# A change to a kernel

A Trainium2 kernel in Tile. Each change is traced through the code before it is run; then its result is given, and at the end why.

## The inputs

From the reference program:

~~~python
D_MODEL = 1024
BATCH = 1
SEQ = 512
DEPTH = 1
MIX_WIDTH = 512
FOX_HEAD_DIM = 64
FOX_HEADS = MIX_WIDTH // FOX_HEAD_DIM
FOX_BLOCK = 128
HGRN_KEY_DIM = 64
HGRN_HEADS = MIX_WIDTH // HGRN_KEY_DIM
HGRN_VAL_DIM = MIX_WIDTH // HGRN_HEADS
HGRN_CHUNK = 64
RWKV_HEAD_DIM = 64
RWKV_HEADS = MIX_WIDTH // RWKV_HEAD_DIM
RWKV_DECAY_RANK = 64
RWKV_ICLR_RANK = 64
RWKV_VRES_RANK = 32
RWKV_GATE_RANK = 128
RWKV_LN_EPS = 64e-5
N_BRANCH = 3
D_FF = 2816
CONV_WIDTH = 3
NORM_EPS = 1e-6
MASK_VALUE = -1e30
LOG_FLOOR = 1e-30
FOX_SIZES = (MIX_WIDTH, MIX_WIDTH, MIX_WIDTH, FOX_HEADS)
HGRN_SIZES = (MIX_WIDTH, MIX_WIDTH, MIX_WIDTH, MIX_WIDTH)
RWKV_SIZES = (MIX_WIDTH, MIX_WIDTH, MIX_WIDTH, RWKV_DECAY_RANK, RWKV_ICLR_RANK, RWKV_GATE_RANK)
GATE_SIZES = (D_MODEL, D_MODEL, D_MODEL)
GROUP_SIZES = (sum(FOX_SIZES), sum(HGRN_SIZES), sum(RWKV_SIZES), sum(GATE_SIZES))
N_IN = sum(GROUP_SIZES)
kernel_name = 'hybrid_fox_hgrn2_rwkv7_block'
_first_inputs = setup_inputs
~~~

The reference program's inputs, by name, type and shape:

~~~text
x: float32 [1, 512, 1024]
c: float32 [1, 1024]
w_ada: float32 [1, 1024, 6144]
b_ada: float32 [1, 6144]
norm1_g: float32 [1, 1024]
norm2_g: float32 [1, 1024]
w_in: float32 [1, 1024, 8456]
fox_b_f: float32 [1, 8]
fox_q_gain: float32 [1, 64]
fox_k_gain: float32 [1, 64]
hgrn_lb: float32 [1, 512]
hgrn_o_gain: float32 [1, 64]
rwkv_mu: float32 [1, 1792]
rwkv_w0: float32 [1, 512]
rwkv_w2: float32 [1, 64, 512]
rwkv_a0: float32 [1, 512]
rwkv_a2: float32 [1, 64, 512]
rwkv_g2: float32 [1, 128, 512]
rwkv_k_k: float32 [1, 512]
rwkv_k_a: float32 [1, 512]
rwkv_r_k: float32 [1, 8, 64]
rwkv_ln_w: float32 [1, 512]
rwkv_ln_b: float32 [1, 512]
rwkv_vres_down: float32 [0, 1024, 32]
rwkv_vres_mu: float32 [0, 32]
rwkv_v0: float32 [0, 512]
rwkv_v2: float32 [0, 32, 512]
w_branch: float32 [1, 3, 512, 1024]
w_out: float32 [1, 1024, 1024]
w_up: float32 [1, 1024, 5632]
conv_w: float32 [1, 3, 5632]
conv_b: float32 [1, 5632]
w_down: float32 [1, 2816, 1024]
~~~

## The kernel

This version passes the check below. Parts that the changes do not touch are left out, as marked.

~~~python
import math
from contextlib import ExitStack
import concourse.bass as bass
import concourse.tile as tile
from concourse import mybir
from concourse._compat import with_exitstack
F32 = mybir.dt.float32
F32R = mybir.dt.float32r
I32 = mybir.dt.int32
AF = mybir.ActivationFunctionType
ALU = mybir.AluOpType
AX = mybir.AxisListType
PSUM = bass.MemoryType.PSUM
DRAM = bass.MemoryType.DRAM
D, S, W, DFF = 1024, 512, 512, 2816
FOX0, HG0, RW0, GA0 = 0, 1544, 3592, 5384
EXPM = math.exp(-0.5)
CONST_COLS = [("ident", 128), ("sel", 128), ("gmask0", 128), ("gmask1", 128), ("tri", 128), ("bones", 128),
              ("hind", 2), ("id64", 64), ("sel8", 8), ("i16", 256), ("causal", 512)]
CONST_OFF, _o = {}, 0
for _n, _w in CONST_COLS:
    CONST_OFF[_n] = (_o, _o + _w)
    _o += _w
NCONST = _o
EARLY = 256
LEVELS = (1, 2, 4, 8, 16, 32)
ROWS = [("b_ada", 48), ("norm1_g", 8), ("norm2_g", 8), ("rwkv_mu", 14), ("rwkv_w0", 4), ("rwkv_a0", 4),
# ... lines 28 to 33 left out
NROWS = _o
@with_exitstack
def block_kernel(ctx: ExitStack, tc: tile.TileContext, I, out, dbg=None, upto=99):
    nc = tc.nc
    sync, v, s, g, pe = nc.sync, nc.vector, nc.scalar, nc.gpsimd, nc.tensor
    P = 128
    cp = ctx.enter_context(tc.tile_pool(name="c", bufs=1))
    hp = ctx.enter_context(tc.tile_pool(name="h", bufs=1))
    wp = ctx.enter_context(tc.tile_pool(name="w", bufs=3))
    bp = ctx.enter_context(tc.tile_pool(name="b", bufs=1))
    dp = ctx.enter_context(tc.tile_pool(name="d", bufs=1, space=DRAM))
    psm = ctx.enter_context(tc.tile_pool(name="psm", bufs=3, space=PSUM))
    psb = ctx.enter_context(tc.tile_pool(name="psb", bufs=5, space=PSUM))
    NP2 = 57
    WB = (4, 8, 8)
    LO_POOL = 3
    ADAB = 4
    MORDER = (1, 0, 2)
    cnt = [0]
    def nm(n):
        cnt[0] += 1
        return f"{n}_{cnt[0]}"
    def T2(n, shape=(P, 512), dt=F32):
        return bp.tile(list(shape), dt, tag="p2", bufs=NP2, name=nm(n))
    def small(n, shape, bufs=2):
        return bp.tile(list(shape), F32, tag="sm_" + n, bufs=bufs, name=nm(n))
    clk = [0.0]
    def mm(o, lhsT, rhs, start=True, stop=True):
        n = rhs.free_size() if hasattr(rhs, "free_size") else math.prod(rhs.shape[1:])
        if rhs.dtype == F32R:
            clk[0] += n / 2400
        else:
            half = (0.5 if lhsT.shape[0] <= 64 else 1.0) * (0.25 if math.prod(lhsT.shape[1:]) <= 32 else 1.0)
            clk[0] += half * max(0.17, n / 600)
        pe.matmul(o, lhsT=lhsT, rhs=rhs, start=start, stop=stop)
    def transpose(o, i, idn):
        clk[0] += 0.11 if i.shape[0] > 64 else 0.07
        pe.transpose(o, i, idn)
    avail = {}
    def need(*keys):
        for k in keys:
            while k not in avail:
                yield None
        t = max(avail[k][0] for k in keys) - clk[0]
        if t > 0:
            yield t
        return [avail[k][1] for k in keys]
    def post(key, val, lat=0.0):
        avail[key] = (clk[0] + lat, val)
    def run(streams):
        live = [[gen, 0.0, False] for gen in streams]
        while live:
            done = False
            for st in live:
                if st[1] > clk[0] + 1e-9:
                    continue
                c0, n0 = clk[0], len(avail)
                try:
                    lat = next(st[0])
                except StopIteration:
                    live.remove(st)
                    done = True
                    break
                if lat is None:
                    continue
                st[1] = clk[0] + lat
                done = True
                break
            if not done:
                later = [st[1] for st in live if st[1] > clk[0] + 1e-9]
                assert later, "streams wait for each other"
                clk[0] = min(later)
    def PSM():
        return psm.tile([P, 512], F32, tag="mm", name=nm("mm"))
    def PSB():
        return psb.tile([P, 512], F32, tag="br", name=nm("br"))
    def dump(name, ap_sb, ap_dram):
        if dbg is not None and name in dbg:
            sync.dma_start(ap_dram(dbg[name]), ap_sb)
    def bc(ap, axis, shape):
        return ap.unsqueeze(axis).broadcast_to(list(shape))
    def as3(t, b):
        return t.rearrange("p (a b) -> p a b", b=b)
    con = cp.tile([P, NCONST], F32, name="con")
    lmask = cp.tile([P, 6, 64], I32, name="lmask")
    sync.dma_start(con[:, 0:EARLY], I["consts"][:, 0:EARLY])
    def K(n):
        a, b = CONST_OFF[n]
        return con[:, a:b]
    ident = K("ident")
    rows = cp.tile([P, 128], F32, name="rows")
# ... lines 125 to 127 left out
        src = I[n]
# ... lines 129 to 140 left out
    cols = cp.tile([P, 128], F32, name="cols")
    v.tensor_copy(cols, ps0[:, :128])
    def C(n, j=0, k=1):
        o = ROW_OFF[n] + j
        return cols[:, o:o + k]
    neghalf = cp.tile([P, 64], F32, name="neghalf")
# ... lines 147 to 150 left out
    cs = small("cs", [P, 8])
    v.tensor_tensor(out=cs, in0=sig_c, in1=C("c", 0, 8), op=ALU.mult)
    cb = cp.tile([P, 8, 32], F32, name="cb")
    v.tensor_copy(cb, bc(cs, 2, [P, 8, 32]))
    modc = cp.tile([P, 48], F32, name="modc")
    def ada_load(j):
        raws = []
        for k in range(8):
            raw = wp.tile([P, 512], F32, tag="ada", bufs=ADAB, name=nm("ada"))
            sync.dma_start(raw, I["w_ada"][0, k * P:(k + 1) * P, j * 512:(j + 1) * 512])
            raws.append(raw)
        return raws
    def ada_mm(raws, ps):
        for k in range(8):
            q = k % 4
            mm(ps[32 * q:32 * q + 32, :], cb[:, k, :], raws[k], k < 4, k >= 4)
            yield 0.0
    def ada_cols(j, part):
        ps = PSB()
        for q in range(4):
            mm(ps[:, q:q + 1], part[:, q * P:(q + 1) * P], K("sel")[:, 0:1])
        v.tensor_tensor(out=modc[:, 4 * j:4 * j + 4], in0=ps[:, 0:4], in1=C("b_ada", 4 * j, 4), op=ALU.add)
    def ada_first(j):
        ps = PSB()
        for _ in ada_mm(ada_load(j), ps):
            pass
        part = T2("adap")
        v.tensor_copy(part, ps)
        ada_cols(j, part)
    ada_first(2)
    ada_first(0)
    for tt in range(4):
        for hf in range(2):
# ... lines 184 to 188 left out
    tri = K("tri")
    def rstd_of(ss, n, eps, dst, w):
        g.tensor_scalar(out=dst, in0=ss, scalar1=1.0 / n, scalar2=eps, op0=ALU.mult, op1=ALU.add)
        g.tensor_tensor(out=dst, in0=dst, in1=neghalf[:, :w], op=ALU.pow)
    hhi = hp.tile([P, 8, 512], F32R, tag="hhi", name="hhi")
    hlo = hp.tile([P, 8, 512], F32R, tag="hlo", name="hlo")
    def norm_transposed(xsrc, gname, sc_j, sh_j, hi, lo):
        sc = small("scg", [P, 8])
        v.scalar_tensor_tensor(out=sc, in0=modc[:, sc_j:sc_j + 8], scalar=1.0, in1=C(gname, 0, 8),
                               op0=ALU.add, op1=ALU.mult)
        xn = []
        for tt in range(4):
# ... lines 201 to 225 left out
    def split(raw, shape, leng):
        hi = wp.tile(list(shape), F32R, tag="whi", bufs=WB[1], name=nm("whi"))
        lo = wp.tile(list(shape), F32R, tag="wlo", bufs=WB[2], name=nm("wlo"))
        s.activation(hi, raw, AF.Copy)
        (g if leng == "g" else v).tensor_tensor(out=lo, in0=raw, in1=hi.bitcast(F32), op=ALU.subtract)
        return hi, lo
    def load(src, r0, nr, c0, ncol):
        nld[0] += 1
        sh = [P, nr // P, ncol]
        raw = wp.tile(sh, F32, tag="raw", bufs=WB[0], name=nm("raw"))
        sync.dma_start(raw, src[r0:r0 + nr, c0:c0 + ncol].rearrange("(k p) n -> p k n", p=P))
        return split(raw, sh, "g" if nld[0] % LO_POOL == 0 else "v")
    def load8(src, c0):
        out_ = []
        for hf in range(2):
            hi, lo = load(src, hf * 512, 512, c0, P)
            out_ += [(hi[:, k, :], lo[:, k, :]) for k in range(4)]
        return out_
    def mm3(ps, lh, ll, rh, rl, first, last):
        mm(ps, lh, rh, first, False)
        mm(ps, lh, rl, False, False)
        mm(ps, ll, rh, False, last)
    w_in = I["w_in"][0]
    HS = [slice(0, 64), slice(64, 128)]
    def chunk_tokens(src, dst, lat=0.0):
        for ch in range(2):
            ps = PSB()
            for cl in range(4):
                c = ch * 4 + cl
                transpose(ps[0:64, cl * P:(cl + 1) * P], src[:, c * 64:(c + 1) * 64], ident)
            pv = ps[0:64].rearrange("p (c e b) -> p c e b", e=2, b=64)
            for hh in range(2):
                for d in dst:
                    s.activation(d(hh, ch), pv[:, :, hh, :], AF.Copy)
            yield lat
    def head_rstd(pss, n, eps, dst):
        v.tensor_scalar(out=dst, in0=pss, scalar1=1.0 / n, scalar2=eps, op0=ALU.mult, op1=ALU.add)
        g.tensor_tensor(out=dst, in0=dst, in1=neghalf[:, :dst.shape[-1]], op=ALU.pow)
    def head_spread(rn):
        rnx = T2("rnx")
        v.tensor_copy(as3(rnx, 64), bc(rn, 2, [P, 8, 64]))
        return rnx
    def head_bcast(rnx):
        psr = PSB()
        for tt in range(4):
            transpose(psr[:, tt * P:(tt + 1) * P], rnx[:, tt * P:(tt + 1) * P], ident)
        return psr
    def head_ss(sq):
        pss = PSB()
        for tt in range(4):
            mm(pss[:, 2 * tt:2 * tt + 2], sq[:, tt * P:(tt + 1) * P], K("hind"))
        return pss[:, 0:8]
# ... lines 278 to 287 left out
    v.tensor_scalar(out=omlb, in0=lb, scalar1=-1.0, scalar2=1.0, op0=ALU.mult, op1=ALU.add)
    def split_y(y):
        hi, lo = T2("yhi", dt=F32R), T2("ylo", dt=F32R)
        s.activation(hi, y, AF.Copy)
        g.tensor_tensor(out=lo, in0=y, in1=hi.bitcast(F32), op=ALU.subtract)
        return hi, lo
    def hgrn(gi):
        sig, q = yield from need(("hf", gi), ("hq", gi))
        gate = T2("gate")
# ... lines 297 to 300 left out
        kb = T2("kt")
        v.tensor_scalar(out=kb, in0=gate, scalar1=-1.0, scalar2=1.0, op0=ALU.mult, op1=ALU.add)
        pr = T2("pr")
# ... lines 304 to 310 left out
        for hh in range(2):
            v.tensor_copy(dg[HS[hh], :], pdv[:, :, hh])
        a = T2("A", [P, 8, 64])
        g.tensor_tensor(out=a, in0=bc(K("id64"), 1, [P, 8, 64]), in1=bc(dg, 2, [P, 8, 64]), op=ALU.mult)
# ... lines 315 to 335 left out
        V = T2("V", [P, 8, 64])
        kt = T2("ktok", [P, 8, 64])
        for src, dst in ((vi, V), (kb, kt)):
            yield from chunk_tokens(src, [lambda hh, ch: dst[HS[hh], ch * 4:ch * 4 + 4, :]])
        yield 1.2
        ps = PSB()
        for c in range(7):
            for hh in range(2):
                mm(ps[HS[hh], c * 64:(c + 1) * 64], kt[HS[hh], c, :], V[HS[hh], c, :])
        mt = T2("M", [P, 8, 64])
# ... lines 346 to 350 left out
        ps = PSB()
# ... lines 352 to 368 left out
        ps = PSB()
# ... lines 370 to 374 left out
        yield 0.8
        dump("yh", y, lambda d: d[gi * P:(gi + 1) * P, :])
        post(("y", 1, gi), split_y(y), 2.0)
    def hgrn_evac(n, gi, ps):
        if n == "hf":
            t = T2("sig")
            s.activation(t, ps, AF.Sigmoid)
        elif n == "hi":
            t = T2("vi")
            s.activation(t, ps, AF.Copy)
        else:
            t, sg = T2(n), T2("sg")
            s.activation(sg, ps, AF.Sigmoid)
            if n == "hq":
                v.tensor_tensor(out=t, in0=ps, in1=sg, op=ALU.mult)
            else:
                v.scalar_tensor_tensor(out=t, in0=ps, scalar=C("hgrn_o_gain"), in1=sg, op0=ALU.mult, op1=ALU.mult)
        post((n, gi), t, 1.5)
    ncum = dp.tile([2, 8, 512], F32, name="ncum")
# ... lines 394 to 398 left out
    def fox_decay():
        ps = PSB()
        for ip, part in enumerate((hhi, hlo)):
            for k in range(8):
                q = k % 4
                mm(ps[32 * q:32 * q + 32, :], wf[:, k, :], part[:, k, :].bitcast(F32), ip == 0 and k < 4,
                   ip == 1 and k >= 4)
        fp = T2("fp")
        s.activation(fp, ps, AF.Copy)
        yield 1.0
        ps = PSB()
        mm(ps[0:8, :], K("sel8"), fp)
        z = T2("z", [8, 512])
        v.tensor_scalar(out=z, in0=ps[0:8, :], scalar1=C("fox_b_f")[0:8, :], scalar2=0.0, op0=ALU.add, op1=ALU.add)
        nz = T2("nz", [8, 512])
        v.scalar_tensor_tensor(out=nz, in0=z, scalar=-1.0, in1=z, op0=ALU.mult, op1=ALU.min)
        yield 1.5
        s.activation(nz, nz, AF.Exp)
        s.activation(nz, nz, AF.Ln, bias=1.0)
        yield 2.0
        v.scalar_tensor_tensor(out=z, in0=z, scalar=0.0, in1=nz, op0=ALU.min, op1=ALU.subtract)
        one = T2("one", [8, 512])
        g.memset(one, 1.0)
        nc_ = [T2("ncum", [8, 512]) for _ in range(2)]
        v.tensor_tensor_scan(out=nc_[0], data0=one, data1=z, initial=0.0, op0=ALU.mult, op1=ALU.add)
        v.tensor_scalar(out=nc_[1], in0=nc_[0], scalar1=-1.0, scalar2=0.0, op0=ALU.mult, op1=ALU.add)
        for i in range(2):
            sync.dma_start(ncum[i], nc_[i])
        yield 0.0
    def fox_evac(n, gi, ps):
        raw = T2(n)
        s.activation(raw, ps, AF.Copy)
        if n == "fv":
            post((n, gi), raw, 1.0)
            return
        sq = T2("qsq")
        s.activation(sq, ps, AF.Square)
        post((n, gi), (raw, sq), 1.5)
    def fox(gi):
        rn = small("qkr", [P, 2, 8])
        raws = yield from need(("fq", gi), ("fk", gi))
        for qi in range(2):
            v.tensor_scalar(out=rn[:, qi, :], in0=head_ss(raws[qi][1]), scalar1=1.0 / 64, scalar2=1e-6, op0=ALU.mult, op1=ALU.add)
        g.tensor_tensor(out=rn, in0=rn, in1=as3(neghalf[:, 0:16], 8), op=ALU.pow)
        QK = []
        for qi in range(2):
# ... lines 445 to 451 left out
        for qi in range(2):
# ... lines 453 to 456 left out
            for hh in range(2):
                v.scalar_tensor_tensor(out=QK[2 * qi + hh][0:64, :], in0=raws[qi][0][HS[hh], :], scalar=gain[HS[hh], :],
                                       in1=psr[HS[hh], :], op0=ALU.mult, op1=ALU.mult)
            yield 0.0
        vc, = yield from need(("fv", gi))
        ps = PSB()
        for tt in range(4):
            transpose(ps[:, tt * P:(tt + 1) * P], vc[:, tt * P:(tt + 1) * P], ident)
        V = T2("fv")
# ... lines 466 to 468 left out
        for tt in range(4):
            n = (tt + 1) * P
            PTs, Ls = [], []
            for hh in range(2):
                QT, KT = QK[hh], QK[2 + hh]
                ps = PSB()
                mm(ps[:, :n], QT[:, tt * P:(tt + 1) * P], KT[:, :n])
                L = T2("L")
                mx = small("mx", [P, 1], 4)
                v.tensor_tensor_reduce(out=L[:, :n], in0=ps[:, :n], in1=K("causal")[:, 512 - n:], scale=1.0, scalar=-3e38,
                                       op0=ALU.add, op1=ALU.max, accum_out=mx)
# ... lines 480 to 494 left out
            for hh in range(2):
# ... lines 496 to 498 left out
                PT = T2("PT")
# ... lines 500 to 512 left out
        yield 0.5
        dump("yf", y, lambda d: d[gi * P:(gi + 1) * P, :])
        post(("y", 0, gi), split_y(y), 2.0)
    wa2 = T2("wa2")
# ... lines 517 to 520 left out
    ones64 = cp.tile([P, 64], F32, name="ones64")
# ... lines 522 to 525 left out
    v.tensor_scalar(out=omka, in0=C("rwkv_k_a", 0, 4), scalar1=-1.0, scalar2=1.0, op0=ALU.mult, op1=ALU.add)
    def rwkv_evac(n, j, ps):
        t = T2(n)
        s.activation(t, ps, AF.Identity, scale=omu[:, j:j + 1], bias=0.0)
        v.scalar_tensor_tensor(out=t[:, 1:], in0=ps[:, :511], scalar=C("rwkv_mu", j), in1=t[:, 1:],
                               op0=ALU.mult, op1=ALU.add)
        lat = 1.8
# ... lines 533 to 539 left out
    def f2(ap):
        return ap.rearrange("p a b -> p (a b)")
    def rwkv(gi):
        gs = slice(gi * P, (gi + 1) * P)
        L1, kx = yield from need(("rwa", 0), ("rk", gi))
        psa = PSB()
        mm(psa, wa2[64:128, gs], L1[64:128, :])
        a = T2("a")
# ... lines 548 to 552 left out
        sq = T2("ksq")
        s.activation(sq, kx, AF.Square, scale=C("rwkv_k_k", gi))
        yield 1.5
        rn = small("rn", [P, 8])
# ... lines 557 to 579 left out
        rx, vx = yield from need(("rr", gi), ("rv", gi))
        wc = small("wc", [P, 8], 2)
        g.tensor_copy(wc, as3(cum, 64)[:, :, 63])
        UV = [T2("UV", [P, 4, 2, 64]) for _ in range(2)]
        MV = [T2("MV", [P, 4, 2, 64]) for _ in range(2)]
        yield from chunk_tokens(vx, [lambda hh, ch: UV[ch][HS[1 - hh], :, hh, :], lambda hh, ch: MV[ch][HS[1 - hh], :, hh, :]])
        AR, BK = [], []
        for hf in range(2):
# ... lines 588 to 601 left out
        G, BT = [[None, None], [None, None]], []
        for hf in range(2):
            for hh in range(2):
# ... lines 605 to 609 left out
                v.tensor_tensor(out=G[hh][hf], in0=as3(ps, 128), in1=bc(K(f"gmask{hh}"), 1, [P, 4, P]), op=ALU.mult)
                yield 0.0
        d1 = dp.tile([64, 256], F32, tag="d1", bufs=2, name=nm("d1"))
        for hh in range(2):
            for hf in range(2):
                for bb in range(4):
                    p0 = hh * 64 + 16 * bb
                    sync.dma_start(d1.rearrange("(e f c b) (i j) -> e f b i c j", e=2, f=2, b=4, j=16)[hh, hf, bb],
                                   G[hh][hf][p0:p0 + 16, :, 16 * bb:16 * bb + 16])
        lt = T2("lt", [64, 2, 16, 16])
        lam, tmp = lt[:, 0], lt[:, 1]
        sync.dma_start(lam.rearrange("p i j -> p (i j)"), d1)
        XZ = T2("XZ", [64, 2, 16, 16])
        X = XZ[:, 0, :, :]
        g.tensor_copy(X.rearrange("p i j -> p (i j)"), K("i16")[0:64, :])
        X16, Z16, M16, M32 = [T2(n, [P, 8, 64]) for n in ("X16", "Z16", "M16", "M32")]
        for t in (X16, Z16, M16, M32):
            g.memset(t, 0.0)
# ... lines 628 to 630 left out
        bv = T2("bv")
        v.tensor_tensor(out=bv, in0=psk, in1=vx, op=ALU.mult)
        yield 0.0
        for hh in range(2):
# ... lines 635 to 642 left out
        for hh in range(2):
            for hf in range(2):
                g8 = G[hh][hf]
                cs_ = slice(hf * 4, hf * 4 + 4)
                for p0 in (0, 32):
                    pr = slice(hh * 64 + p0, hh * 64 + p0 + 16)
                    g.tensor_copy(M16[pr, cs_, p0 + 16:p0 + 32], g8[pr, :, p0 + 16:p0 + 32])
                pr = slice(hh * 64, hh * 64 + 32)
                g.tensor_copy(M32[pr, cs_, 32:64], g8[pr, :, 32:64])
        yield 5.0
        for st in range(15):
# ... lines 654 to 657 left out
            yield 0.5
        g.tensor_copy(XZ[:, 1, :, :], X.rearrange("p i j -> p j i"))
        d2 = dp.tile([2, 64, 256], F32, tag="d2", bufs=2, name=nm("d2"))
        sync.dma_start(d2.rearrange("x s e -> s x e"), XZ.rearrange("p x i j -> p x (i j)"))
        for x, t in ((0, X16), (1, Z16)):
            for hh in range(2):
                for bb in range(4):
                    p0 = hh * 64 + 16 * bb
                    sync.dma_start(t[p0:p0 + 16, :, 16 * bb:16 * bb + 16],
                                   d2[x].rearrange("(e c b) (i j) -> e b i c j", e=2, b=4, j=16)[hh, bb])
        yield 1.0
        for hh in range(2):
            for hf in range(2):
                s.activation(G[hh][hf][HS[hh], :, 0:64], AR[hf][HS[hh], :, 0, :], AF.Copy)
        yield 5.0
        def pairmm(lh, rh):
            ps = PSB()
            for c in range(8):
                for hh in range(2):
                    mm(ps[HS[hh], c * 64:(c + 1) * 64], lh[HS[hh], c, :], rh[HS[hh], c, :])
            return as3(ps, 64)
        Y16 = T2("Y16", [P, 8, 64])
        s.activation(Y16, pairmm(M16, X16), AF.Copy)
        yield 0.8
        X32 = T2("X32", [P, 8, 64])
        v.tensor_tensor(out=X32, in0=X16, in1=pairmm(Z16, Y16), op=ALU.subtract)
        Z32 = T2("Z32", [P, 8, 64])
        v.tensor_tensor(out=Z32, in0=Z16, in1=pairmm(Y16, Z16), op=ALU.subtract)
        yield 0.5
        Y32 = T2("Y32", [P, 8, 64])
        s.activation(Y32, pairmm(M32, X32), AF.Copy)
        yield 0.8
        Z64 = T2("Z64", [P, 8, 64])
        v.tensor_tensor(out=Z64, in0=Z32, in1=pairmm(Y32, Z32), op=ALU.subtract)
        yield 0.8
        ot = T2("ot", [P, 8, 64])
        xst = T2("xst", [P, 4, 2, 64])
        for c in range(8):
            hf, cl = c // 4, c % 4
            uv, mv = UV[hf][:, cl], MV[hf][:, cl]
# ... lines 698 to 717 left out
            if c < 7:
                for hh in range(2):
                    mm(ps[HS[hh], 128:192], BT[hh][:, c, :], uv[:, hh, :])
                mvn = MV[(c + 1) // 4][:, (c + 1) % 4]
# ... lines 722 to 737 left out
        sm = small("gsum", [P, 8])
# ... lines 739 to 743 left out
        sq = T2("gsq", [P, 8, 64])
# ... lines 745 to 753 left out
        ps = PSB()
# ... lines 755 to 760 left out
        s.activation(y, ps, AF.Identity, scale=C("rwkv_ln_w", gi), bias=C("rwkv_ln_b", gi))
# ... lines 762 to 766 left out
        post(("y", 2, gi), split_y(y), 2.0)
    gt1 = [T2("gt1") for _ in range(2)]
    gt2 = [T2("gt2") for _ in range(2)]
    mg = [T2("mg") for _ in range(8)]
    def proj(c0, evac, *arg, after=None):
        def compute(w):
            if after:
                yield from need(after)
            ps = PSM()
            for k in range(8):
                mm3(ps, w[k][0], w[k][1], hhi[:, k, :], hlo[:, k, :], k == 0, k == 7)
                yield 0.0
            evac(*arg, ps)
        return lambda: load8(w_in, c0), compute
    def gate_evac(key, ps):
        t = T2("gt")
        s.activation(t, ps, AF.Sigmoid)
        post(key, t)
    def merge(i, mt, first):
        def compute(w):
            whi, wlo = w
            y = []
            for k in range(4):
                y += yield from need(("y", i, k))
            ps = PSM()
            for k in range(4):
                mm3(ps, whi[:, k, :], wlo[:, k, :], y[k][0], y[k][1], k == 0, k == 3)
                yield 0.0
            gt, = yield from need(("gate", i, mt))
            if first:
                v.tensor_tensor(out=mg[mt], in0=ps, in1=gt, op=ALU.mult)
            else:
                v.tensor_tensor(out=gt, in0=ps, in1=gt, op=ALU.mult)
                g.tensor_tensor(out=mg[mt], in0=mg[mt], in1=gt, op=ALU.add)
        return lambda: load(I["w_branch"][0, i], 0, 512, mt * P, P), compute
    def ada_job(j, dst=None):
        def ld():
            bb = None
            if dst is not None:
                bb = T2("bb")
                sync.dma_start(bb, I["b_ada"][0:1, j * 512:(j + 1) * 512].partition_broadcast(P)[:, 0, :])
            return ada_load(j), bb
        def compute(w):
            ps = PSM()
            yield from ada_mm(w[0], ps)
            part = T2("adap")
            v.tensor_copy(part, ps)
            yield 1.0
            if dst is None:
                ada_cols(j, part)
            else:
                ps = PSM()
                mm(ps, K("sel"), part)
                v.tensor_tensor(out=dst, in0=ps, in1=w[1], op=ALU.add)
        return ld, compute
    def big(jobs):
        w = jobs[0][0]()
        for i, (_, compute) in enumerate(jobs):
            wn = jobs[i + 1][0]() if i + 1 < len(jobs) else None
            yield from compute(w)
            yield 0.0
            w = wn
    jobs = [proj(RW0 + 12 * P, rwkv_evac, "rwa", 12)]
    ADA = {0: [], 1: [ada_job(6), ada_job(7), ada_job(8)], 2: [ada_job(9), ada_job(4, gt1[0]), ada_job(5, gt1[1])],
           3: [ada_job(10, gt2[0]), ada_job(11, gt2[1])]}
    for gi in range(4):
        gate = None if gi < 2 else ("start", gi - 1)
        for n, j in (("rk", 4 + gi), ("rr", gi), ("rv", 8 + gi)):
            jobs.append(proj(RW0 + j * P, rwkv_evac, n, j, after=gate))
        for n, o in (("hf", 512), ("hq", 0), ("hi", 1024), ("hg", 1536)):
            jobs.append(proj(HG0 + o + gi * P, hgrn_evac, n, gi))
        if gi == 0:
            jobs.append(proj(RW0 + 13 * P, rwkv_evac, "rg", 13))
        for n, o in (("fq", 0), ("fk", 512), ("fv", 1024)):
            jobs.append(proj(FOX0 + o + gi * P, fox_evac, n, gi))
        jobs += ADA[gi]
    first = True
    for i in MORDER:
        jobs += [proj(GA0 + i * D + mt * P, gate_evac, ("gate", i, mt)) for mt in range(8)]
        jobs += [merge(i, mt, first) for mt in range(8)]
        first = False
    def each(f):
        for gi in range(4):
            post((f.__name__, gi), None)
            if all((n, gi) in avail for n in ("rwkv", "hgrn", "fox")):
                post(("start", gi), None)
            yield from f(gi)
    def foxes():
        yield from fox_decay()
        yield from each(fox)
    run([each(rwkv), each(hgrn), foxes(), big(jobs)])
    for k in range(8):
        dump("mg", mg[k], lambda d: d[k * P:(k + 1) * P, :])
    mhi = hp.tile([P, 8, 512], F32R, tag="hhi", name="mhi")
    mlo = hp.tile([P, 8, 512], F32R, tag="hlo", name="mlo")
# ... lines 862 to 865 left out
    for k in range(8):
        for q in range(2):
            raw = wp.tile([P, 512], F32, tag="raw", bufs=WB[0], name=nm("wo"))
# ... lines 869 to 874 left out
    for tt in range(4):
        for hf in range(2):
            sync.dma_start(x1[tt][hf], I["x"][0, tt * P:(tt + 1) * P, hf * 512:(hf + 1) * 512])
    for tt in range(4):
# ... lines 879 to 887 left out
    for tt in range(4):
        for q in range(2):
            dump("x1", x1[tt][q], lambda d: d[tt * P:(tt + 1) * P, q * 512:(q + 1) * 512])
    h2hi = hp.tile([P, 8, 512], F32R, tag="hhi", name="h2hi")
    h2lo = hp.tile([P, 8, 512], F32R, tag="hlo", name="h2lo")
# ... lines 893 to 896 left out
    cw = cp.tile([P, 4, 44], F32, name="cw")
    ps = PSB()
# ... lines 899 to 902 left out
    ACT = []
    for j in range(22):
        us = []
        for part in range(2):
# ... lines 907 to 924 left out
    acc = [PSM() for _ in range(3)] + [PSB() for _ in range(5)]
# ... lines 926 to 932 left out
    for tt in range(4):
# ... lines 934 to 939 left out
def _constants(np):
# ... lines 941 to 943 left out
    sel = np.zeros((128, 128))
# ... lines 945 to 949 left out
    c["gmask0"] = m
    c["gmask1"] = m
# ... lines 952 to 961 left out
    for mm in LEVELS:
        masks.append((s_ // (2 * mm) == t_ // (2 * mm)) & (t_ % (2 * mm) >= mm) & (s_ % (2 * mm) < mm))
    return np.ascontiguousarray(con), np.ascontiguousarray(np.concatenate(masks, axis=1).astype(np.int32))
_INS = ['x', 'c', 'w_ada', 'b_ada', 'norm1_g', 'norm2_g', 'w_in', 'fox_b_f', 'fox_q_gain', 'fox_k_gain',
# ... lines 966 to 968 left out
def kernel(**inputs):
# ... lines 970 to 978 left out
    for name, a in feeds.items():
        arrays[f"in_{name}_dram"] = a
        aps[name] = nc.dram_tensor(f"in_{name}_dram", a.shape, _mybir.dt.from_np(a.dtype), kind="ExternalInput").ap()
    out = nc.dram_tensor("out_0_dram", (1, S, D), F32, kind="ExternalOutput").ap()
# ... lines 983 to 987 left out
~~~

## The check

Each version is built for the chip and then run in the instruction-level simulator with its race detector on. The run must end, and the outputs must be finite and agree with the reference within bounds. A version can fail by a data race, a semaphore race, a deadlock, NaN or inf, wrong values, a read of memory that it has not written, or a refusal by the build. The simulator fills memory that was never written with NaN and refuses most reads of bytes that still belong to an earlier tile. Tile gives a tile its slot at its first write; tiles of one tag take their slots in the order in which the code first writes them, while other ready work may be reordered; a deadlock over slots is found when the kernel is built. The race detector takes semaphore waits and drains, with what follows from them, as order. Queue order serves between TensorE's matmuls and transposes, except in the row-tile case below; on another engine it does not order a compute instruction's write after an earlier compute instruction's read, whatever the distance. It also counts as data races, when nothing orders them, two engines on one PSUM bank and 32-partition quadrant, reads included; two matmuls from different row tiles of one tiling mode into one bank and quadrant; and two Pool instructions in which different Q7 cores both read or both write the same 16 partitions, the cores being counted from each operand's start partition. A wait on an engine's compute instruction covers its earlier compute instructions. Most reads of SBUF or PSUM bytes last written under another tensor's name are refused, padding included.

## Change 1, to the kernel above

~~~diff
--- before.py
+++ after.py
@@ -16,7 +16,7 @@
 FOX0, HG0, RW0, GA0 = 0, 1544, 3592, 5384
 EXPM = math.exp(-0.5)
 CONST_COLS = [("ident", 128), ("sel", 128), ("gmask0", 128), ("gmask1", 128), ("tri", 128), ("bones", 128),
-              ("hind", 2), ("id64", 64), ("sel8", 8), ("i16", 256), ("causal", 512)]
+              ("hind", 2), ("half16", 2), ("half32", 2), ("id64", 64), ("sel8", 8), ("i16", 256), ("causal", 512)]
 CONST_OFF, _o = {}, 0
 for _n, _w in CONST_COLS:
     CONST_OFF[_n] = (_o, _o + _w)
@@ -44,8 +44,8 @@
     dp = ctx.enter_context(tc.tile_pool(name="d", bufs=1, space=DRAM))
     psm = ctx.enter_context(tc.tile_pool(name="psm", bufs=3, space=PSUM))
     psb = ctx.enter_context(tc.tile_pool(name="psb", bufs=5, space=PSUM))
-    NP2 = 57
-    WB = (4, 8, 8)
+    NP2 = 63
+    WB = (3, 6, 6)
     LO_POOL = 3
     ADAB = 4
     MORDER = (1, 0, 2)
@@ -247,17 +247,15 @@
         mm(ps, ll, rh, False, last)
     w_in = I["w_in"][0]
     HS = [slice(0, 64), slice(64, 128)]
-    def chunk_tokens(src, dst, lat=0.0):
-        for ch in range(2):
-            ps = PSB()
-            for cl in range(4):
-                c = ch * 4 + cl
-                transpose(ps[0:64, cl * P:(cl + 1) * P], src[:, c * 64:(c + 1) * 64], ident)
-            pv = ps[0:64].rearrange("p (c e b) -> p c e b", e=2, b=64)
+    def chunk_tokens(src, dst):
+        ps = PSB()
+        for tt in range(4):
+            transpose(ps[:, tt * P:(tt + 1) * P], src[:, tt * P:(tt + 1) * P], ident)
+        for par in range(2):
+            pv = ps[HS[par]].rearrange("p (c e b) -> p c e b", e=2, b=64)
             for hh in range(2):
                 for d in dst:
-                    s.activation(d(hh, ch), pv[:, :, hh, :], AF.Copy)
-            yield lat
+                    s.activation(d(hh, par), pv[:, :, hh, :], AF.Copy)
     def head_rstd(pss, n, eps, dst):
         v.tensor_scalar(out=dst, in0=pss, scalar1=1.0 / n, scalar2=eps, op0=ALU.mult, op1=ALU.add)
         g.tensor_tensor(out=dst, in0=dst, in1=neghalf[:, :dst.shape[-1]], op=ALU.pow)
@@ -336,8 +334,9 @@
         V = T2("V", [P, 8, 64])
         kt = T2("ktok", [P, 8, 64])
         for src, dst in ((vi, V), (kb, kt)):
-            yield from chunk_tokens(src, [lambda hh, ch: dst[HS[hh], ch * 4:ch * 4 + 4, :]])
-        yield 1.2
+            chunk_tokens(src, [lambda hh, par: dst[HS[hh], par::2, :]])
+            yield 0.0
+        yield 1.8
         ps = PSB()
         for c in range(7):
             for hh in range(2):
@@ -374,7 +373,7 @@
         v.tensor_tensor(out=y, in0=ps, in1=og, op=ALU.mult)
         yield 0.8
         dump("yh", y, lambda d: d[gi * P:(gi + 1) * P, :])
-        post(("y", 1, gi), split_y(y), 2.0)
+        post(("y", 1, gi), y, 0.0)
     def hgrn_evac(n, gi, ps):
         if n == "hf":
             t = T2("sig")
@@ -428,17 +427,16 @@
     def fox_evac(n, gi, ps):
         raw = T2(n)
         s.activation(raw, ps, AF.Copy)
-        if n == "fv":
-            post((n, gi), raw, 1.0)
-            return
-        sq = T2("qsq")
-        s.activation(sq, ps, AF.Square)
-        post((n, gi), (raw, sq), 1.5)
+        post((n, gi), raw, 1.0)
     def fox(gi):
         rn = small("qkr", [P, 2, 8])
         raws = yield from need(("fq", gi), ("fk", gi))
+        sqs = [T2("qsq") for _ in range(2)]
         for qi in range(2):
-            v.tensor_scalar(out=rn[:, qi, :], in0=head_ss(raws[qi][1]), scalar1=1.0 / 64, scalar2=1e-6, op0=ALU.mult, op1=ALU.add)
+            s.activation(sqs[qi], raws[qi], AF.Square)
+        yield 1.2
+        for qi in range(2):
+            v.tensor_scalar(out=rn[:, qi, :], in0=head_ss(sqs[qi]), scalar1=1.0 / 64, scalar2=1e-6, op0=ALU.mult, op1=ALU.add)
         g.tensor_tensor(out=rn, in0=rn, in1=as3(neghalf[:, 0:16], 8), op=ALU.pow)
         QK = []
         for qi in range(2):
@@ -455,7 +453,7 @@
             psr = head_bcast(rnx)
             gain = qg8 if qi == 0 else C("fox_k_gain")
             for hh in range(2):
-                v.scalar_tensor_tensor(out=QK[2 * qi + hh][0:64, :], in0=raws[qi][0][HS[hh], :], scalar=gain[HS[hh], :],
+                v.scalar_tensor_tensor(out=QK[2 * qi + hh][0:64, :], in0=raws[qi][HS[hh], :], scalar=gain[HS[hh], :],
                                        in1=psr[HS[hh], :], op0=ALU.mult, op1=ALU.mult)
             yield 0.0
         vc, = yield from need(("fv", gi))
@@ -512,7 +510,7 @@
             yield 0.0
         yield 0.5
         dump("yf", y, lambda d: d[gi * P:(gi + 1) * P, :])
-        post(("y", 0, gi), split_y(y), 2.0)
+        post(("y", 0, gi), y, 0.5)
     wa2 = T2("wa2")
     sync.dma_start(wa2[0:64, :], I["rwkv_w2"][0])
     sync.dma_start(wa2[64:128, :], I["rwkv_a2"][0])
@@ -539,8 +537,14 @@
         post((n, j % 4 if j < 12 else 0), t, lat)
     def f2(ap):
         return ap.rearrange("p a b -> p (a b)")
-    def rwkv(gi):
+    def dview(t, off, dims):
+        flat = t if len(t.shape) == 1 else t.rearrange("a b -> (a b)")
+        base = flat[0:1]
+        return bass.AP(base.tensor, base.offset + off, dims)
+    def rwkv_a(gi):
         gs = slice(gi * P, (gi + 1) * P)
+        if gi > 1:
+            yield from need(("chained", gi - 2))
         L1, kx = yield from need(("rwa", 0), ("rk", gi))
         psa = PSB()
         mm(psa, wa2[64:128, gs], L1[64:128, :])
@@ -580,9 +584,6 @@
         rx, vx = yield from need(("rr", gi), ("rv", gi))
         wc = small("wc", [P, 8], 2)
         g.tensor_copy(wc, as3(cum, 64)[:, :, 63])
-        UV = [T2("UV", [P, 4, 2, 64]) for _ in range(2)]
-        MV = [T2("MV", [P, 4, 2, 64]) for _ in range(2)]
-        yield from chunk_tokens(vx, [lambda hh, ch: UV[ch][HS[1 - hh], :, hh, :], lambda hh, ch: MV[ch][HS[1 - hh], :, hh, :]])
         AR, BK = [], []
         for hf in range(2):
             hs = slice(hf * 256, hf * 256 + 256)
@@ -600,6 +601,7 @@
         v.scalar_tensor_tensor(out=rk, in0=rx, scalar=C("rwkv_r_k", gi), in1=kx, op0=ALU.mult, op1=ALU.mult)
         yield 3.0
         G, BT = [[None, None], [None, None]], []
+        Ld = T2("Ld", [P, 8, 64])
         for hf in range(2):
             for hh in range(2):
                 hs = HS[hh]
@@ -607,24 +609,18 @@
                 for cl in range(4):
                     mm(ps[:, cl * P:(cl + 1) * P], f2(BK[hf][hs, cl]), f2(AR[hf][hs, cl]))
                 G[hh][hf] = T2("G", [P, 4, 128])
+                s.activation(Ld[hs, hf * 4:hf * 4 + 4, :], as3(ps, 128)[hs, :, 0:64], AF.Copy)
                 v.tensor_tensor(out=G[hh][hf], in0=as3(ps, 128), in1=bc(K(f"gmask{hh}"), 1, [P, 4, P]), op=ALU.mult)
                 yield 0.0
-        d1 = dp.tile([64, 256], F32, tag="d1", bufs=2, name=nm("d1"))
+        d1 = dp.tile([8 * 8320], F32, tag="d1", bufs=2, name=nm("d1"))
         for hh in range(2):
-            for hf in range(2):
-                for bb in range(4):
-                    p0 = hh * 64 + 16 * bb
-                    sync.dma_start(d1.rearrange("(e f c b) (i j) -> e f b i c j", e=2, f=2, b=4, j=16)[hh, hf, bb],
-                                   G[hh][hf][p0:p0 + 16, :, 16 * bb:16 * bb + 16])
+            sync.dma_start(dview(d1, hh * 4160, [[64, 64], [8320, 8], [1, 64]]), Ld[HS[hh]])
         lt = T2("lt", [64, 2, 16, 16])
         lam, tmp = lt[:, 0], lt[:, 1]
-        sync.dma_start(lam.rearrange("p i j -> p (i j)"), d1)
+        sync.dma_start(lam, dview(d1, 0, [[1040, 64], [64, 16], [1, 16]]))
         XZ = T2("XZ", [64, 2, 16, 16])
         X = XZ[:, 0, :, :]
         g.tensor_copy(X.rearrange("p i j -> p (i j)"), K("i16")[0:64, :])
-        X16, Z16, M16, M32 = [T2(n, [P, 8, 64]) for n in ("X16", "Z16", "M16", "M32")]
-        for t in (X16, Z16, M16, M32):
-            g.memset(t, 0.0)
         yield 1.0
         psk = PSB()
         mm(psk, K("bones"), rk)
@@ -640,16 +636,7 @@
             s.activation(bt, as3(ps, 64), AF.Copy)
             BT.append(bt)
             yield 0.0
-        for hh in range(2):
-            for hf in range(2):
-                g8 = G[hh][hf]
-                cs_ = slice(hf * 4, hf * 4 + 4)
-                for p0 in (0, 32):
-                    pr = slice(hh * 64 + p0, hh * 64 + p0 + 16)
-                    g.tensor_copy(M16[pr, cs_, p0 + 16:p0 + 32], g8[pr, :, p0 + 16:p0 + 32])
-                pr = slice(hh * 64, hh * 64 + 32)
-                g.tensor_copy(M32[pr, cs_, 32:64], g8[pr, :, 32:64])
-        yield 5.0
+        yield 4.0
         for st in range(15):
             n, w = 15 - st, st + 1
             v.tensor_tensor(out=tmp[:, 0:n, 0:w], in0=bc(lam[:, st, st + 1:], 2, [64, n, w]),
@@ -657,44 +644,68 @@
             v.tensor_tensor(out=X[:, st + 1:, 0:w], in0=X[:, st + 1:, 0:w], in1=tmp[:, 0:n, 0:w], op=ALU.subtract)
             yield 0.5
         g.tensor_copy(XZ[:, 1, :, :], X.rearrange("p i j -> p j i"))
-        d2 = dp.tile([2, 64, 256], F32, tag="d2", bufs=2, name=nm("d2"))
-        sync.dma_start(d2.rearrange("x s e -> s x e"), XZ.rearrange("p x i j -> p x (i j)"))
-        for x, t in ((0, X16), (1, Z16)):
-            for hh in range(2):
-                for bb in range(4):
-                    p0 = hh * 64 + 16 * bb
-                    sync.dma_start(t[p0:p0 + 16, :, 16 * bb:16 * bb + 16],
-                                   d2[x].rearrange("(e c b) (i j) -> e b i c j", e=2, b=4, j=16)[hh, bb])
+        d2 = dp.tile([2, 8 * 2048], F32, tag="d2", bufs=2, name=nm("d2"))
+        Xc = T2("Xc", [P, 2, 8, 16])
+        for x in range(2):
+            sync.dma_start(d2[x].rearrange("(s e) -> s e", e=256), XZ[:, x].rearrange("p i j -> p (i j)"))
+            sync.dma_start(Xc[:, x], dview(d2, x * 8 * 2048, [[16, 128], [2048, 8], [1, 16]]))
+        UV = [T2("UV", [P, 4, 2, 64]) for _ in range(2)]
+        MV = [T2("MV", [P, 4, 2, 64]) for _ in range(2)]
         yield 1.0
+        chunk_tokens(vx, [lambda hh, par: UV[par][HS[1 - hh], :, hh, :], lambda hh, par: MV[par][HS[1 - hh], :, hh, :]])
+        yield 5.0
+        Q = [slice(32 * q, 32 * q + 32) for q in range(4)]
+        XZ16 = T2("XZ16", [P, 2, 8, 32])
+        v.tensor_tensor(out=XZ16.rearrange("p x c (b j) -> p (x c) b j", b=2),
+                        in0=Xc.rearrange("p x c j -> p (x c) j").unsqueeze(2).broadcast_to([P, 16, 2, 16]),
+                        in1=K("half16").unsqueeze(1).unsqueeze(3).broadcast_to([P, 16, 2, 16]), op=ALU.mult)
+        yield 0.7
+        ps = PSB()
+        for c in range(8):
+            for q in range(4):
+                mm(ps[Q[q], c * 32:c * 32 + 32], G[q // 2][c // 4][Q[q], c % 4, 32 * (q % 2):32 * (q % 2) + 32], XZ16[Q[q], 0, c, :])
+        Y16 = T2("Y16", [P, 8, 32])
+        s.activation(Y16, ps[:, 0:256].rearrange("p (c j) -> p c j", j=32), AF.Copy)
+        yield 0.6
+        ps = PSB()
+        for c in range(8):
+            for q in range(4):
+                mm(ps[Q[q], c * 32:c * 32 + 32], XZ16[Q[q], 1, c, :], Y16[Q[q], c, :])
+            for q in range(4):
+                mm(ps[Q[q], 256 + c * 32:256 + c * 32 + 32], Y16[Q[q], c, :], XZ16[Q[q], 1, c, :])
+        XZ32 = T2("XZ32", [P, 2, 8, 32])
+        v.tensor_tensor(out=XZ32, in0=XZ16, in1=ps.rearrange("p (x c j) -> p x c j", x=2, j=32), op=ALU.subtract)
+        yield 0.8
+        Z64 = T2("Z64", [P, 8, 64])
+        v.tensor_tensor(out=Z64.rearrange("p c (b j) -> p c b j", b=2), in0=bc(XZ32[:, 1], 2, [P, 8, 2, 32]),
+                        in1=K("half32").unsqueeze(1).unsqueeze(3).broadcast_to([P, 8, 2, 32]), op=ALU.mult)
+        ps = PSB()
+        for c in range(8):
+            for hh in range(2):
+                mm(ps[Q[2 * hh + 1], c * 32:c * 32 + 32], G[hh][c // 4][Q[2 * hh], c % 4, 32:64], XZ32[Q[2 * hh], 0, c, :])
+        Y32 = T2("Y32", [P, 8, 32])
         for hh in range(2):
+            s.activation(Y32[Q[2 * hh + 1]], ps[Q[2 * hh + 1], 0:256].rearrange("p (c j) -> p c j", j=32), AF.Copy)
+        yield 0.8
+        ps = PSB()
+        for c in range(8):
+            for hh in range(2):
+                mm(ps[Q[2 * hh], c * 32:c * 32 + 32], Y32[Q[2 * hh + 1], c, :], XZ32[Q[2 * hh + 1], 1, c, :])
+        for hh in range(2):
+            v.tensor_scalar(out=Z64[Q[2 * hh], :, 32:64], in0=ps[Q[2 * hh], 0:256].rearrange("p (c j) -> p c j", j=32),
+                            scalar1=-1.0, scalar2=0.0, op0=ALU.mult, op1=ALU.add)
             for hf in range(2):
                 s.activation(G[hh][hf][HS[hh], :, 0:64], AR[hf][HS[hh], :, 0, :], AF.Copy)
-        yield 5.0
-        def pairmm(lh, rh):
-            ps = PSB()
-            for c in range(8):
-                for hh in range(2):
-                    mm(ps[HS[hh], c * 64:(c + 1) * 64], lh[HS[hh], c, :], rh[HS[hh], c, :])
-            return as3(ps, 64)
-        Y16 = T2("Y16", [P, 8, 64])
-        s.activation(Y16, pairmm(M16, X16), AF.Copy)
-        yield 0.8
-        X32 = T2("X32", [P, 8, 64])
-        v.tensor_tensor(out=X32, in0=X16, in1=pairmm(Z16, Y16), op=ALU.subtract)
-        Z32 = T2("Z32", [P, 8, 64])
-        v.tensor_tensor(out=Z32, in0=Z16, in1=pairmm(Y16, Z16), op=ALU.subtract)
-        yield 0.5
-        Y32 = T2("Y32", [P, 8, 64])
-        s.activation(Y32, pairmm(M32, X32), AF.Copy)
-        yield 0.8
-        Z64 = T2("Z64", [P, 8, 64])
-        v.tensor_tensor(out=Z64, in0=Z32, in1=pairmm(Y32, Z32), op=ALU.subtract)
-        yield 0.8
+        post(("A", gi), (G, BT, AR, UV, MV, Z64, wc, bv), 1.2)
+        yield 0.0
+    def rwkv_b(gi):
+        gs = slice(gi * P, (gi + 1) * P)
+        (G, BT, AR, UV, MV, Z64, wc, bv), = yield from need(("A", gi))
         ot = T2("ot", [P, 8, 64])
         xst = T2("xst", [P, 4, 2, 64])
         for c in range(8):
             hf, cl = c // 4, c % 4
-            uv, mv = UV[hf][:, cl], MV[hf][:, cl]
+            uv, mv = UV[c % 2][:, c // 2], MV[c % 2][:, c // 2]
             ps = PSB()
             for hh in range(2):
                 ho = HS[1 - hh]
@@ -718,7 +729,7 @@
             if c < 7:
                 for hh in range(2):
                     mm(ps[HS[hh], 128:192], BT[hh][:, c, :], uv[:, hh, :])
-                mvn = MV[(c + 1) // 4][:, (c + 1) % 4]
+                mvn = MV[(c + 1) % 2][:, (c + 1) // 2]
                 for hh in range(2):
                     hs = HS[hh]
                     if c > 0:
@@ -735,6 +746,7 @@
                 mm(o, G[hh][hf][:, cl, 64:128], uv[:, hh, :], c == 0, True)
             s.activation(ot[:, c, :], ps[:, 192:256], AF.Copy)
             yield 0.3
+        post(("chained", gi), None)
         sm = small("gsum", [P, 8])
         v.tensor_reduce(out=sm, in_=ot, axis=AX.X, op=ALU.add, negate=True)
         v.tensor_scalar(out=sm, in0=sm, scalar1=1.0 / 64, scalar2=0.0, op0=ALU.mult, op1=ALU.add)
@@ -764,97 +776,119 @@
         v.tensor_tensor(out=y, in0=y, in1=psg, op=ALU.mult)
         yield 1.2
         dump("yr", y, lambda d: d[gi * P:(gi + 1) * P, :])
-        post(("y", 2, gi), split_y(y), 2.0)
+        post(("y", 2, gi), y, 0.0)
     gt1 = [T2("gt1") for _ in range(2)]
     gt2 = [T2("gt2") for _ in range(2)]
-    mg = [T2("mg") for _ in range(8)]
+    mg = []
     def proj(c0, evac, *arg, after=None):
         def compute(w):
-            if after:
-                yield from need(after)
             ps = PSM()
             for k in range(8):
                 mm3(ps, w[k][0], w[k][1], hhi[:, k, :], hlo[:, k, :], k == 0, k == 7)
                 yield 0.0
             evac(*arg, ps)
-        return lambda: load8(w_in, c0), compute
+        return lambda: load8(w_in, c0), compute, after
     def gate_evac(key, ps):
         t = T2("gt")
         s.activation(t, ps, AF.Sigmoid)
         post(key, t)
+    def ysplit(i):
+        def compute(_):
+            for k in range(4):
+                y, = yield from need(("y", i, k))
+                hi, lo = T2("yhi", dt=F32R), T2("ylo", dt=F32R)
+                s.activation(hi, y, AF.Copy)
+                (g if k % 2 else v).tensor_tensor(out=lo, in0=y, in1=hi.bitcast(F32), op=ALU.subtract)
+                post(("ys", i, k), (hi, lo))
+        return lambda: None, compute, [("y", i, k) for k in range(4)]
     def merge(i, mt, first):
         def compute(w):
             whi, wlo = w
             y = []
             for k in range(4):
-                y += yield from need(("y", i, k))
+                y += yield from need(("ys", i, k))
             ps = PSM()
             for k in range(4):
                 mm3(ps, whi[:, k, :], wlo[:, k, :], y[k][0], y[k][1], k == 0, k == 3)
                 yield 0.0
             gt, = yield from need(("gate", i, mt))
             if first:
+                mg.append(T2("mg"))
                 v.tensor_tensor(out=mg[mt], in0=ps, in1=gt, op=ALU.mult)
             else:
                 v.tensor_tensor(out=gt, in0=ps, in1=gt, op=ALU.mult)
                 g.tensor_tensor(out=mg[mt], in0=mg[mt], in1=gt, op=ALU.add)
-        return lambda: load(I["w_branch"][0, i], 0, 512, mt * P, P), compute
-    def ada_job(j, dst=None):
-        def ld():
-            bb = None
-            if dst is not None:
+        return lambda: load(I["w_branch"][0, i], 0, 512, mt * P, P), compute, [("y", i, k) for k in range(4)]
+    ones = cp.tile([P, P], F32, name="ones")
+    g.memset(ones, 1.0)
+    def ada_stream():
+        yield 60.0
+        for j in (6, 7, 8, 9, 4, 5, 10, 11):
+            raws = ada_load(j)
+            acc = T2("adac")
+            yield 3.0
+            for k in range(8):
+                if k == 0:
+                    v.tensor_scalar(out=acc, in0=raws[k], scalar1=cs[:, 0:1], scalar2=0.0, op0=ALU.mult, op1=ALU.add)
+                else:
+                    v.scalar_tensor_tensor(out=acc, in0=raws[k], scalar=cs[:, k:k + 1], in1=acc, op0=ALU.mult, op1=ALU.add)
+                yield 3.0
+            ps = PSB()
+            if 6 <= j < 10:
+                for q in range(4):
+                    mm(ps[:, q:q + 1], acc[:, q * P:(q + 1) * P], ones[:, 0:1])
+                v.tensor_tensor(out=modc[:, 4 * j:4 * j + 4], in0=ps[:, 0:4], in1=C("b_ada", 4 * j, 4), op=ALU.add)
+            else:
                 bb = T2("bb")
                 sync.dma_start(bb, I["b_ada"][0:1, j * 512:(j + 1) * 512].partition_broadcast(P)[:, 0, :])
-            return ada_load(j), bb
-        def compute(w):
-            ps = PSM()
-            yield from ada_mm(w[0], ps)
-            part = T2("adap")
-            v.tensor_copy(part, ps)
-            yield 1.0
-            if dst is None:
-                ada_cols(j, part)
-            else:
-                ps = PSM()
-                mm(ps, K("sel"), part)
-                v.tensor_tensor(out=dst, in0=ps, in1=w[1], op=ALU.add)
-        return ld, compute
+                mm(ps, ones, acc)
+                dst = (gt1 if j < 6 else gt2)[j % 2]
+                v.tensor_tensor(out=dst, in0=ps, in1=bb, op=ALU.add)
+            yield 3.0
     def big(jobs):
-        w = jobs[0][0]()
-        for i, (_, compute) in enumerate(jobs):
-            wn = jobs[i + 1][0]() if i + 1 < len(jobs) else None
-            yield from compute(w)
+        def pick():
+            for i, job in enumerate(jobs):
+                if all(k in avail for k in job[2]):
+                    del jobs[i]
+                    return job, job[0]()
+            return None
+        nxt = None
+        while jobs or nxt:
+            if nxt is None:
+                nxt = pick()
+            if nxt is None:
+                yield None
+                continue
+            cur, nxt = nxt, pick()
+            yield from cur[0][1](cur[1])
             yield 0.0
-            w = wn
-    jobs = [proj(RW0 + 12 * P, rwkv_evac, "rwa", 12)]
-    ADA = {0: [], 1: [ada_job(6), ada_job(7), ada_job(8)], 2: [ada_job(9), ada_job(4, gt1[0]), ada_job(5, gt1[1])],
-           3: [ada_job(10, gt2[0]), ada_job(11, gt2[1])]}
+    jobs = [proj(RW0 + 12 * P, rwkv_evac, "rwa", 12, after=[])]
     for gi in range(4):
-        gate = None if gi < 2 else ("start", gi - 1)
+        def gate(n):
+            return [(n, gi - 1)] if gi else []
         for n, j in (("rk", 4 + gi), ("rr", gi), ("rv", 8 + gi)):
-            jobs.append(proj(RW0 + j * P, rwkv_evac, n, j, after=gate))
+            jobs.append(proj(RW0 + j * P, rwkv_evac, n, j, after=gate("rwkv_a")))
         for n, o in (("hf", 512), ("hq", 0), ("hi", 1024), ("hg", 1536)):
-            jobs.append(proj(HG0 + o + gi * P, hgrn_evac, n, gi))
+            jobs.append(proj(HG0 + o + gi * P, hgrn_evac, n, gi, after=gate("hgrn")))
         if gi == 0:
-            jobs.append(proj(RW0 + 13 * P, rwkv_evac, "rg", 13))
+            jobs.append(proj(RW0 + 13 * P, rwkv_evac, "rg", 13, after=[]))
         for n, o in (("fq", 0), ("fk", 512), ("fv", 1024)):
-            jobs.append(proj(FOX0 + o + gi * P, fox_evac, n, gi))
-        jobs += ADA[gi]
-    first = True
+            jobs.append(proj(FOX0 + o + gi * P, fox_evac, n, gi, after=gate("fox")))
+    first, late = True, [("fox", 3)]
     for i in MORDER:
-        jobs += [proj(GA0 + i * D + mt * P, gate_evac, ("gate", i, mt)) for mt in range(8)]
+        jobs.append(ysplit(i))
+        jobs += [proj(GA0 + i * D + mt * P, gate_evac, ("gate", i, mt), after=late) for mt in range(8)]
+        late = late + [("y", i, k) for k in range(4)]
         jobs += [merge(i, mt, first) for mt in range(8)]
         first = False
     def each(f):
         for gi in range(4):
             post((f.__name__, gi), None)
-            if all((n, gi) in avail for n in ("rwkv", "hgrn", "fox")):
-                post(("start", gi), None)
             yield from f(gi)
     def foxes():
         yield from fox_decay()
         yield from each(fox)
-    run([each(rwkv), each(hgrn), foxes(), big(jobs)])
+    run([each(rwkv_b), each(rwkv_a), each(hgrn), foxes(), ada_stream(), big(jobs)])
     for k in range(8):
         dump("mg", mg[k], lambda d: d[k * P:(k + 1) * P, :])
     mhi = hp.tile([P, 8, 512], F32R, tag="hhi", name="mhi")
@@ -947,8 +981,12 @@
     sp, tp = i[:, None] % 64, i[None, :] % 64
     rho = i[None, :] >= 64
     m = np.where(rho, sp <= tp, sp < tp).astype(np.float64)
-    c["gmask0"] = m
-    c["gmask1"] = m
+    off = (i[:, None] % 64) // 16 != (i[None, :] % 64) // 16
+    for hh in range(2):
+        own = (i[:, None] // 64 == hh) & (i[None, :] < 64)
+        c[f"gmask{hh}"] = np.where(own & ~off, 0.0, m)
+    c["half16"] = (i[:, None] % 32) // 16 == np.arange(2)[None, :]
+    c["half32"] = (i[:, None] % 64) // 32 == np.arange(2)[None, :]
     c["tri"] = i[:, None] <= i[None, :]
     c["bones"] = (i[:, None] // 64) == (i[None, :] // 64)
     c["hind"] = (i[:, None] // 64) == np.arange(2)[None, :]
~~~

### Trace

1. Hunks in order:
- `CONST_COLS` gains `half16` and `half32`, two columns each.
- `NP2` goes 57 to 63; `WB` goes (4,8,8) to (3,6,6).
- `chunk_tokens` uses one PSB bank and full 128x128 transposes; destinations are indexed by parity.
- `hgrn` uses the new form. `y` is posted unsplit, likewise in `fox` and `rwkv_b`.
- `fox_evac` no longer squares; `fox` does.
- `rwkv` splits into `rwkv_a` and `rwkv_b`, with `dview`, `Ld`, flat `d1`/`d2`, `Xc` and 32-wide combines.
- `ysplit`, lazy `mg`, `ones`, `ada_stream`, a picking `big` and new gates are added.
- `gmask0/1` lose the own-head diagonal 16-blocks.

2. `chunk_tokens`. Transpose tt puts token tt*128+r on partition r. So `ps[HS[par]]`, column block tt, is chunk 2*tt+par. hgrn writes `dst[HS[hh], par::2, :]`, chunks par, par+2, par+4, par+6. rwkv writes `UV[par][..., tt, hh]` and reads `UV[c % 2][:, c // 2]`: c=0 gives (0,0), c=3 gives (1,1), c=7 gives (1,3). `mvn` uses the same rule, and for c=6 it is MV[1][3]. The lambdas are consumed before the loop variable moves on. Indices agree.

3. `d1`. Address written: c*8320 + hh*4160 + 64s + t, maximum 58240+4160+4032+63 = 66495 of 66560. The read row n starts at 1040n. With n = 8c+4hh+bb this is 8320c+4160hh+1040bb, and 1040 = 16*64+16 steps one diagonal block. The last read is 65520+975 = 66495. Every read lies in a 4096-element written part, so the 64-element gaps are untouched. `Ld` is unmasked, but the recursion reads only `lam[:, st, st + 1:]`, the strict upper part. No NaN source here.

4. `d2`. XZ row s goes to 256s. `Xc` reads 16p+2048c+j. With p = 64hh+16bb+i that is 2048c+1024hh+256bb+16i+j, row s = 8c+4hh+bb. Exact match; last address 2032+14336+15 = 16383. Does the hand-built AP keep its dependency? It is built on `base.tensor` with `base.offset`, the same handle that the other side writes, so access history by tensor covers it. The Trainium skill does not say more, and this is a residual risk.

5. The 16-to-32 combine. `XZ16` places the 16 columns at b = (p%32)//16. G's 32x32 block has its diagonal 16-blocks zeroed by the new mask (own partitions, columns < 64) and its lower part by sp<tp. That leaves what M16 held. Matmul q uses rows Q[q] and writes quadrant q, so no two row tiles meet in one bank and quadrant. Columns 0..255 hold Y16. The next bank fills 256+256 columns, all read by `XZ32`. Signs match the old X16 - Z16.T@Y16 and Z16 - Y16.T@Z16.

6. The 32-to-64 combine. Y32 = G[Q0 rows, 32:64].T @ X32[Q0] goes to Q1 (Q3 for hh=1), from row tiles 0 and 2. Then Y32[Q1].T @ Z32[Q1] goes to Q0, from row tiles 1 and 3. Each bank-quadrant has one row tile. `Z64` is first written everywhere through `half32`; then `Z64[Q[2*hh], :, 32:64]` takes -product. The lower-left is zero by the mask. Every matmul is its own group with `start=True`, so cleared written-bits harm nothing. Start partitions 0/32/64/96 are the tile positions that the Trainium skill's TensorE page names.

7. Is diagonal data missing for another reader of G? The printed readers are the combine and columns 64:128; columns 0:64 of HS[hh] are overwritten from AR. The overwrite follows the last combine read in program order, so Tile orders it. Lines 698-717 are left out.

8. Operand legality. The new DVE ops take at most one PSUM input, and two-SBUF-input ops start at partition 0. The largest pattern is partition plus three dims. Removed Pool copies leave no Pool consumer without a producer; `M16`, `M32`, `X16` are not named in printed lines afterwards.

9. `ada_stream`. acc = sum over k of raw_k*cs_k, then `ones` sums partitions, giving cs @ w_ada. j=4,5,10,11 map to gt1[0], gt1[1], gt2[0], gt2[1]. Eight raws in four slots: raw 4's DMA waits for raw 0's DVE reader, which depends only on raw 0, `cs` and `acc`, whose slot is not behind the raws in the p2 tag. It drains.

10. Lifetimes between halves. `wc` has two slots. `rwkv_a(2)` starts after `("chained", 0)`, posted after chain 0's last `wc` use. At most two sets are live. Each new `ps = PSB()` is evacuated before a yield, so the five banks are not piled up by `rwkv_a`.

11. `big`. Can `merge` be picked before its gate? merge(1) needs only y(1,*); its gates need ("fox",3). If hgrn(3) ended before fox(2), `need(("gate",...))` would stall `big` and the assert would fire. Group 2's fox jobs precede group 3's four hgrn projections, some 5 µs each by `clk`, and hgrn(3) itself follows, so fox(2) should end first. Likewise merge(0) needs y(0,*), its gates y(1,*); hgrn has list and stream priority. The latencies are partly left out, so this stays open but unlikely.

12. Slots in p2. Live tiles late are mg 8, gates 8, split 8, gt 4, y of other branches, and up to two rwkv sets of 14 plus temporaries. The gating and the rise to 63 address this; an exact peak cannot be formed with `fox`, `hgrn` and `rwkv_evac` partly left out.

13. Space. 2 KiB slots: 63+16+3+6+6+4 = 98, or 200704 bytes (before: 97). The usable memory is about 212,800, leaving about 12,100. Printed constants: con 6464, rows 512, cols 512, neghalf 256, cb 1024, modc 192, ones 512, ones64 256, cw 704 = 10432. `lmask` adds 1536 if reserved, giving 11968; printed small tiles add about 600, reaching roughly 12570, a few hundred bytes over. `lmask` has no printed write or read, and the page's limit is only approximate. Without it the sum is near 11030 and fits. The total cannot be closed.

14. Weighing. Arithmetic, layouts, row tiles and orders all close. Open are the space margin, the p2 peak and the pick order, all of them build-time matters. No certain fault is found. The riskiest new access is the `Xc` read through `dview(d2, ...)`, closed by the address identity in step 4. The forecast is a pass, with refusal for space as the main alternative and a slot deadlock next.

Verdict before the run: it passes the check (chance of passing: 64 in 100).

### Result

The version was refused by the build.

~~~text
ValueError: Not enough space for pool "b" with 127.875 kb per partition, max_allocated=0 in MemoryType.SB. There was 126.15625 kb per partition left
  Pool allocated at kernel.py:43
  line 1022, in kernel: block_kernel(tc, aps, out)
~~~

## Trying a fix

Pool "b" asks for 127.875 kb: 63 slots of 2 kb in `p2` are 126, the `sm_` tiles the other 1.875. After the other SBUF pools 126.15625 remain, so 1.71875 are missing. Step 13 came near this total but left it open. `NP2 = 63` adds 12 kb; `WB = (3, 6, 6)` returns 2 + 4 + 4 = 10; `ones` takes 0.5 and the four constant columns 16 bytes. The net rise is 2.515625 kb, against 0.796875 free before, if padding adds nothing. The rise of `NP2` set it off. A repair must free at least 1.71875 kb. One `ada` slot frees 2. It spares the `p2` count that the new lifetimes lean on, and only `ada_load` takes that tag in the printed lines.

~~~diff
--- before.py
+++ after.py
@@ -48,5 +48,5 @@
     WB = (3, 6, 6)
     LO_POOL = 3
-    ADAB = 4
+    ADAB = 3
     MORDER = (1, 0, 2)
     cnt = [0]
~~~

Pool "b" then has 128.15625 kb for its 127.875, with 0.28125 to spare. Three `ada` slots still drain: each raw tile has one reader, and neither the matmuls of `ada_first` nor the `acc` chain of `ada_stream` needs a later raw tile before freeing an earlier one. The code order, and with it the order of `p2` first writes, stays. What the refusal may have hidden is a slot deadlock in `p2` or a race in the new combines; the first weighs more. Chance of passing: 76 in 100.

The patched version passed the check.

The passing run confirms that three `ada` slots fit and drain, with `NP2 = 63` kept; the patched version was not run on a chip. It cures the fault and gives up one slot of load look-ahead. `NP2 = 62` would also free enough space, but no printed run shows that it drains. Padding does matter, so 0.796875 free before and a net rise of 2.515625 are both wrong: `con` pads to 6464 bytes with 1610 or 1614 columns, so 0.78125 kb was free and the net rise was 2.5 kb.

## Why change 1 failed

The deciding rule comes from the message: a pool's full reservation must fit in what the earlier pools left. What protected these lines before the change was a spare of 800 bytes, since the four new constant columns vanish in padding. The Trainium skill's SBUF page gives about 208 KiB usable. That agrees roughly with 70 KiB for "h" and "w" and with "c", whose printed tiles with `lmask` come to 11.6875.

On a chip. The build refuses this version, so no program exists and nothing reaches a chip.

The trace in hindsight. Step 13 had the deciding sum and dropped it. It set `lmask` aside because it "has no printed write or read", though `lmask = cp.tile([P, 6, 64], I32, name="lmask")` is declared in pool "c". That an unused tile costs no pool space was assumed, not checked.

Printed items alone, with `lmask` counted, give 200704 + 10432 + 1536 + 576 = 213248 bytes against about 212,800, which is about 400 over. Unprinted tiles can only add, so this was a lower bound already past the limit, even though the exact total could not be closed. The sum without `lmask` fits only because it counts about 600 bytes of small tiles: with the 1920 that the message implies, 200704 + 10432 + 1920 = 213056, still about 200 over. The limit being approximate was a fair doubt, but it does not favour a pass.

Step 14's "No certain fault is found" inherits this. The slot peak and pick order left open in steps 11 and 12 did no harm in the patched version, which keeps the p2 count and the job order.

To carry over. When a change adds slots or tiles near the SBUF limit, add every declared tile in bytes, those with no visible use included. If the printed tiles alone exceed the limit, treat a refusal as the forecast.
